# A change to a kernel

A Trainium2 kernel in raw Bass. Each change is traced through the code before it is run; then its result is given, and at the end why.

## The inputs

From the reference program:

~~~python
D_MODEL = 1024
BATCH = 1
SEQ = 256
DEPTH = 2
N_A = DEPTH // 2
N_B = DEPTH - N_A
N_DENSE = (DEPTH + 1) // 2
N_MOE = DEPTH // 2
HEAD_DIM = 128
N_HEADS_A = D_MODEL // HEAD_DIM
N_KV_HEADS_A = 2
GROUP_A = N_HEADS_A // N_KV_HEADS_A
N_IDX_HEADS = 8
IDX_DIM = 64
MAX_TOPK = 256
N_HEADS_B = D_MODEL // HEAD_DIM
ROPE_THETA = 500000.0
ROT_FRAC = 4
Q_BLOCK = 128
NORM_EPS = 1e-6
D_FF = 2816
N_EXPERTS = 8
TOP_K_EXPERTS = 2
A_Q = N_HEADS_A * HEAD_DIM
A_K = N_KV_HEADS_A * HEAD_DIM
A_V = N_KV_HEADS_A * HEAD_DIM
A_QI = N_IDX_HEADS * IDX_DIM
A_KI = IDX_DIM
A_WI = N_IDX_HEADS
A_IN = A_Q + A_K + A_V + A_QI + A_KI + A_WI
A_SPLITS = (A_Q, A_Q + A_K, A_Q + A_K + A_V, A_Q + A_K + A_V + A_QI, A_Q + A_K + A_V + A_QI + A_KI)
KV_B = 2 * N_HEADS_B * HEAD_DIM
kernel_name = "yoco_dsa_stickbreaking_moe_block"
_drawn_inputs = setup_inputs
def setup_inputs(seed: int = 0) -> dict:
    key = jax.random.key(seed)
    ks = iter(jax.random.split(key, 32))
    def w(shape, fan_in):
        return jax.random.normal(next(ks), shape, jnp.float32) * (fan_in ** -0.5)
    def gain(shape):
        return 1.0 + 0.02 * jax.random.normal(next(ks), shape, jnp.float32)
    return {
        "x": jax.random.normal(next(ks), (BATCH, SEQ, D_MODEL), jnp.float32),
        "a_norm_w": gain((N_A, D_MODEL)),
        "a_w_in": w((N_A, D_MODEL, A_IN), D_MODEL),
        "a_q_norm_w": gain((N_A, HEAD_DIM)),
        "a_k_norm_w": gain((N_A, HEAD_DIM)),
        "a_w_out": w((N_A, A_Q, D_MODEL), A_Q),
        "kv_norm_w": gain((D_MODEL,)),
        "kv_w": w((D_MODEL, KV_B), D_MODEL),
        "b_norm_w": gain((N_B, D_MODEL)),
        "b_w_q": w((N_B, D_MODEL, N_HEADS_B * HEAD_DIM), D_MODEL),
        "b_w_out": w((N_B, N_HEADS_B * HEAD_DIM, D_MODEL), N_HEADS_B * HEAD_DIM),
        "ffn_norm_w": gain((DEPTH, D_MODEL)),
        "dense_w_gate_up": w((N_DENSE, D_MODEL, 2 * D_FF), D_MODEL),
        "dense_w_down": w((N_DENSE, D_FF, D_MODEL), D_FF),
        "moe_router_w": w((N_MOE, D_MODEL, N_EXPERTS), D_MODEL),
        "moe_w_gate_up": w((N_MOE, N_EXPERTS, D_MODEL, 2 * D_FF), D_MODEL),
        "moe_w_down": w((N_MOE, N_EXPERTS, D_FF, D_MODEL), D_FF),
    }
def setup_inputs(seed=0):
    import zlib
    import numpy as np
    out = dict(_drawn_inputs(seed))
    spreads = {}
    factors = {'a_q_norm_w': 3.475, 'a_k_norm_w': 3.697, 'kv_norm_w': 2.736, 'b_norm_w': 3.362}
    for name, (base, spread) in spreads.items():
        noise = np.random.default_rng([zlib.crc32(name.encode()), seed]).standard_normal(out[name].shape)
        drawn = base * np.exp(spread * noise) if base else spread * noise
        out[name] = __import__('jax').numpy.asarray(drawn.astype(out[name].dtype))
    for name, factor in factors.items():
        out[name] = (out[name] * factor).astype(out[name].dtype)
    return out
~~~

## The kernel

This version passes the check below. Parts that the changes do not touch are left out, as marked.

~~~python
import concourse.bass as bass
from concourse import mybir
from concourse.alu_op_type import AluOpType as ALU
from contextlib import ExitStack
P = 128
TOK = 256
NT = TOK // P
DM = 1024
KD = DM // P
HD = 128
NH = 8
NKV = 2
GROUP = NH // NKV
IH, ID = 8, 64
# ... lines 15 to 20 left out
NEXP = 8
SLOTS = 96
CHUNKS = -(-TOK // SLOTS)
JOBS = NEXP * CHUNKS
# ... lines 25 to 31 left out
NO_SLOT = -1.0e4
K_ID, K_BEFORE, K_UPTO, K_ONES, K_IMASK, K_SLOT, K_COS, K_SIN = 0, 128, 256, 384, 512, 768, 864, 896
K_EPS, K_ROW, K_TOKEN = 928, 929, 945
K_HD_EPS = 947
K_END = 948
NORM_A, NORM_F0, NORM_F1, NORM_KV, NORM_B = range(5)
T_IN, T_OUT, T_DENSE = 0, 5, 7
T_BQ, T_BK, T_BV, T_BO = T_DENSE + STEPS, T_DENSE + STEPS + 2, T_DENSE + STEPS + 4, T_DENSE + STEPS + 6
T_MOE = T_BO + 2
E_COLS = (1024, 1024, 768)
GROUPS = len(E_COLS)
# ... lines 43 to 45 left out
def program(nc, x, a_norm_w, a_w_in, a_q_norm_w, a_k_norm_w, a_w_out, kv_norm_w, kv_w, b_norm_w,
            b_w_q, b_w_out, ffn_norm_w, dense_w_gate_up, dense_w_down, moe_router_w,
            moe_w_gate_up, moe_w_down, consts, out):
    f32, f32r, i32 = mybir.dt.float32, mybir.dt.float32r, mybir.dt.int32
# ... lines 50 to 52 left out
    with ctx:
        def sb(name, shape, dt=f32):
            return ctx.enter_context(nc.sbuf_tensor(name, shape, dt))
        def sem(name):
            return ctx.enter_context(nc.semaphore(name))
        up_ring = sb("up_ring", [P, RING, 4096])
        dn_ring = sb("dn_ring", [P, RING, 2048])
        with nc.sbuf_tensor("up_more0", [P, 4096], f32) as up_more0:
            pass
        up_hi = sb("up_hi", [P, 2, 2048], f32r)
        with nc.sbuf_tensor("up_more1", [P, 4096], f32) as up_more1:
            pass
        up_lo = sb("up_lo", [P, 2, 2048], f32r)
        with nc.sbuf_tensor("uT_in", [P, KD, TOK], f32) as uT_in:
            pass
        dn_hi = sb("dn_hi", [P, 2, DM], f32r)
        dn_lo = sb("dn_lo", [P, 2, DM], f32r)
        cst = sb("cst", [P, K_END])
        h = sb("h", [P, NT, DM])
        u = sb("u", [P, NT, DM])
        with nc.sbuf_tensor("e_mem", [P, 4096], f32) as e_mem:
            pass
        uT_hi = sb("uT_hi", [P, KD, TOK], f32r)
        uT_lo = sb("uT_lo", [P, KD, TOK], f32r)
        q_T = sb("q_T", [P, NH, TOK])
        hid_hi = sb("hid_hi", [P, 512], f32r)
        hid_lo = sb("hid_lo", [P, 512], f32r)
        work = sb("work", [P, 6 * 384])
        kT_a = sb("kT_a", [P, NKV, TOK])
        norm_rows = sb("norm_rows", [5 * KD, P])
        nw = sb("nw", [P, 5 * KD])
        qk_w = sb("qk_w", [P, 2, HD])
        router = sb("router", [P, KD, NEXP])
        mean_sq = sb("mean_sq", [P, 4, NT, 2])
        rs = sb("rs", [P, 4, NT])
        one_out = sb("one_out", [1, 1])
        qk_rs = sb("qk_rs", [P, NT, NH + NKV])
        q_table = sb("q_table", [P, 4, NT, 16])
        w_idx = sb("w_idx", [P, NT, IH])
        top8 = sb("top8", [P, NT, 8])
        soft = sb("soft", [P, 3, NT * NH])
        rt = sb("rt", [P, 10, NT, NEXP])
        slot_of = sb("slot_of", [P, NT, JOBS + 1])
        gate_of = sb("gate_of", [P, NT, JOBS + 1])
        n_last_job = sb("n_last_job", [P, 1], i32)
# ... lines 98 to 105 stand in the diff
        eps, hd_eps = cst[:, K_EPS:K_EPS + 1], cst[:, K_HD_EPS:K_HD_EPS + 1]
        slot_no = cst[:, K_SLOT:K_SLOT + SLOTS]
        expert_row = cst[:, K_ROW:K_ROW + NT * NEXP].rearrange("p (t e) -> p t e", t=NT)
        cos = cst[:, K_COS:K_COS + 32].rearrange("p (t f) -> p t f", t=NT)
        sin = cst[:, K_SIN:K_SIN + 32].rearrange("p (t f) -> p t f", t=NT)
        pj_rest = work[:, 0:NT * (A_IN - DM)].rearrange("p (t c) -> p t c", t=NT)
# ... lines 112 to 155 left out
        m_hid = e_mem[:, 0:768]
        m_pick = work[:, 1536:1536 + NT * SLOTS].rearrange("p (t c) -> p t c", t=NT)
        m_pickT = work[0:SLOTS, 1792:1792 + TOK]
        q_flat = q_T[:, :, :].rearrange("p h t -> p (h t)")
        h_T = q_T
        route_T = work[0:NEXP, 0:TOK]
        m_y = q_flat[0:SLOTS, 0:DM]
        m_u = q_flat[:, DM:DM + KD * SLOTS]
# ... lines 164 to 170 stand in the diff
        uT_bank = ((4, 5, 6, 7), (0, 1, 6, 7), (2, 3, 4, 5))
        bq_pair, bk_pair = (0, 3), (1, 2)
        gather_bank = (4, 5, 7, 3)
        bank = [pair[i // 2][:, 512 * (i % 2):512 * (i % 2) + 512] for i in range(8)]
        ident_in, consts_in, rows_in, qkw_in, router_in = (sem(n) for n in
# ... lines 176 to 182 left out
        up_h, up_l, up_used = sem("up_h"), sem("up_l"), sem("up_used")
# ... lines 184 to 202 left out
        bk_sb, bq_sb = sem("bk_sb"), sem("bq_sb")
# ... lines 204 to 213 left out
        e_pick, e_pickT, e_pickT_sb = sem("e_pick"), sem("e_pickT"), sem("e_pickT_sb")
        e_up_in = [sem(f"e_up_in{n}") for n in range(2)]
        e_gather, e_u, e_u_now = sem("e_gather"), sem("e_u"), sem("e_u_now")
        e_y_left = sem("e_y_left")
        e_scatter, e_added, out_done = sem("e_scatter"), sem("e_added"), sem("out_done")
        y_out, y_saved, tick_done, tick_last = sem("y_out"), sem("y_saved"), sem("tick_done"), sem("tick_last")
        y_zero, y_cleared = sem("y_zero"), sem("y_cleared")
# ... lines 221 to 227 stand in the diff
        def index_tile(half):
            return up_ring[:, half, 0:4 * I_COLS].rearrange("p (k c) -> p k c", k=4)
        def expert_slot(i):
            return i % E_UP % E_RING
        def expert_tile(i):
# ... lines 233 to 240 left out
        def ffn_up(s):
            return up_ring[:, s, :].rearrange("p (k g c) -> p k g c", k=KD, g=2)
        def ffn_dn(s):
            return dn_ring[:, s, :].rearrange("p (b n) -> p b n", b=2)
        def tile_part(m):
            for first in (T_OUT, T_BO):
                if 2 * first <= m < 2 * first + 4:
                    return first + m % 2, (m - 2 * first) // 2
# ... lines 249 to 251 left out
        def up_arrived(n):
            return 16 * sum(2 if T_DENSE <= m < T_DENSE + STEPS or m in (T_IN + 2, T_IN + 4) else 1 for m in range(n % RING, n + 1, RING))
        def dn_arrived(n):
            return 16 * (n // RING + 1)
        def job_arrived(first, i, k, before_jobs, transfers):
            slot = [(first + j) % RING for j in range(STEPS)]
# ... lines 258 to 275 left out
        THIRD = SLOTS // 3
# ... lines 277 to 284 left out
        def raw_piece(n, cols=512):
            tile, part = tile_part(n)
# ... lines 287 to 293 left out
        def _(sp):
            for t in range(NT):
                sp.dma_start(h[:, t, :], x[0, P * t:P * t + P, :]).then_inc(x_in[t], 16)
            def columns(n, w, *blocks):
                if n >= RING:
                    sp.wait_ge(*((up_used, 2 * (n - RING + 1)) if n - RING < T_OUT else (up_l, split_end(n - RING))))
                src = w.rearrange("(k p) c -> p k c", p=P)
                cols, at = sum(size for _, size in blocks), 0
                for c0, size in blocks:
                    sp.dma_start(up_tile(n, cols)[:, :, at:at + size], src[:, :, c0:c0 + size]).then_inc(up_in[n % RING], 16)
                    at += size
            for half, k0, k1, arrived in ((0, 0, 2, idx_first), (0, 2, 4, up_in[0]), (1, 0, 4, up_in[1])):
                rows = slice(512 * half + P * k0, 512 * half + P * k1)
                sp.dma_start(index_tile(half)[:, k0:k1, :],
                             a_w_in[0, rows, C_QI:C_QI + I_COLS].rearrange("(k p) c -> p k c", p=P)).then_inc(arrived, 16)
            sp.dma_start(cst[:, P:K_END], consts[:, P:K_END]).then_inc(consts_in, 16)
# ... lines 310 to 319 left out
            for i in range(STEPS + DN_LATE):
                if i < STEPS:
                    n = T_DENSE + i
                    sp.wait_ge(*((up_used, 2 * (n - RING + 1)) if n - RING < T_OUT else (up_l, split_end(n - RING))))
# ... lines 324 to 338 left out
            def expert_up(i, e):
                g, c0 = i // 4, sum(E_COLS[:i // 4])
                for part in range(2):
                    k = 4 * (i % 2) + 2 * part
                    src = eup[bass.ds(e, 1), :, k:k + 2, i % 4 // 2, c0:c0 + E_COLS[g]]
                    sp.dma_start(expert_cols(i)[:, 2 * part:2 * part + 2, :], src.rearrange("e p k c -> (e p) k c"))\
                      .then_inc(expert_in(i), 16)
            def expert_dn(m, e):
                s = (STEPS + m) % RING
                src = edn[bass.ds(e, 1), :, m, :]
                sp.dma_start(dn_ring[:, s, :], src.rearrange("e p c -> (e p) c")).then_inc(dn_in[s], 16)
# ... lines 350 to 359 left out
            sp.wait_ge(up_used, 2 * T_MOE)
            for i in range(RING, E_RING):
                expert_up(i, 0)
            def job(k, e, next_e, first=False, last=False):
                for i in range(E_RING, E_UP + E_RING):
                    if i < E_UP or not last:
                        sp.wait_ge(up_used, tile_done(i - E_RING, k))
# ... lines 367 to 375 left out
            last_job = sp.value_load(n_last_job[0:1, 0:1], min_val=NEXP - 1, max_val=JOBS - 1)
# ... lines 377 to 389 left out
        def _(pe):
# ... lines 391 to 429 left out
            pe.transpose(bank[0][:, 0:5 * KD], norm_rows[:, :], ident[0:5 * KD, 0:5 * KD]).then_inc(nw_ps, 1)
# ... lines 431 to 439 left out
            def project_split(j, half, t):
# ... lines 441 to 447 left out
                if t == 1:
                    mm.then_inc(up_used, 1)
                elif half == 1:
                    mm.then_inc(proj_ps, 1)
            def project(j, t, ks=range(KD)):
# ... lines 453 to 460 left out
                if ks[-1] == KD - 1:
                    mm.then_inc(up_used, 1)
# ... lines 463 to 471 left out
            def index_scores(t, heads, first_bank):
                keys = P * (t + 1)
                for n, i in enumerate(heads):
                    part = slice(ID * (i % 2), ID * (i % 2) + ID)
# ... lines 476 to 479 left out
            def heads_T(n, ps):
                src = k_raw if n == 0 else q_heads(n - 1)
# ... lines 482 to 485 left out
            def logits(g):
# ... lines 487 to 492 left out
                for b in range(n // per_bank):
                    part = ps[:, keys * per_bank * b:keys * per_bank * (b + 1)].rearrange("p (i s) -> p i s", i=per_bank)
# ... lines 495 to 515 left out
            for t in range(NT):
                index_products(0, t, (2, 3)).then_inc(up_used, 1)
            pe.wait_ge(up_in[1], up_arrived(1))
            for t in range(NT):
                index_products(1, t, range(4)).then_inc(up_used, 1)
# ... lines 521 to 565 left out
            for n in range(2 * T_OUT, 2 * T_OUT + 4):
# ... lines 567 to 582 left out
                mm.then_inc(up_used, 1)
            def columns_tokens(n, p0, c0s, second_half=None, uT_before=None):
# ... lines 585 to 594 left out
                mm.then_inc(up_used, 1)
# ... lines 596 to 647 left out
            def sticks_kept(j):
                pe.wait_ge(sp_done, j + 1)
                for i in range(2):
                    ps, src = bank[2 * (j % 3) + i], sp[j][:, i, :]
# ... lines 652 to 663 left out
            def values(m):
# ... lines 665 to 672 left out
                mm.then_inc(up_used, 1)
# ... lines 674 to 704 left out
            def keep_clock(n):
                for _ in range(n):
                    pe.matmul(bank[3], ident, cst[:, 0:512], start=True, stop=True)
# ... lines 708 to 710 left out
            for n in range(2 * T_BO, 2 * T_BO + 4):
                (_, part), half = tile_part(n), n % 2
# ... lines 713 to 715 left out
                for t in range(NT):
                    mm = token_columns(n, t, bank[2 * half + t], 512, 4 + 2 * part if half == 0 and t == 0 else None)
                    if t == 0 and part == 1:
# ... lines 719 to 724 left out
                mm.then_inc(up_used, 1)
# ... lines 726 to 732 left out
            for t in range(NT):
                pe.wait_ge((routeT_act, routeT_dve)[t], 1)
                mm = pe.transpose(bank[1][:, NEXP * t:NEXP * t + NEXP], route_T[:, P * t:P * t + P], ident[0:NEXP, 0:NEXP])
            mm.then_inc(route_ps, 1)
            keep_clock(2)
            pe.wait_ge(sel_done, 1)
            routed = rt[:, 5]
            pe.matmul(bank[6][:, 0:8], before, routed[:, 0, :], start=True, stop=True)
            pe.matmul(bank[6][:, 8:16], ones, routed[:, 0, :], start=True, stop=False)
            pe.matmul(bank[6][:, 8:16], before, routed[:, 1, :], start=False, stop=True).then_inc(rank_ps, 1)
# ... lines 743 to 755 stand in the diff
                    c = SLOTS * (k % 2)
                    for t in range(NT):
                        mm = pe.matmul(bank[gather_bank[k // 2]][:, c:c + SLOTS], h[:, t, P * k:P * k + P], m_pick[:, t, :],
# ... lines 759 to 770 stand in the diff
                return v[THIRD * place:THIRD * place + THIRD, :]
            def expert_up(k, i):
                job, tile = k + i // E_UP, i % E_UP
                g = tile // 4
                pe.wait_ge(expert_in(i), job_up_arrived(tile, job))
# ... lines 776 to 786 left out
                for j in range(4):
                    k_row = 4 * (tile % 2) + j
                    for n in range(3):
                        rows = m_u_now[:, SLOTS * k_row + THIRD * n:SLOTS * k_row + THIRD * n + THIRD]
                        for place in range(4):
                            out = part_of(ps, place)[:, 256 * n:256 * n + cols].rearrange("p (m c) -> p m c", c=64)
                            mm = on_third(out, rows, w[:, j, :, 64 * place:64 * place + 64], place,
                                          k_row == 0 and n != 1, k_row == KD - 1)
                mm.then_inc(up_used, 1)
            def hidden_third(m, f, n):
                g = m // 4
                block = 2 * (n * (hidden_cols(g) // 64) + m % 4) + f
                return m_hT[:, g, THIRD * block:THIRD * block + THIRD]
            def expert_dn(k, i):
# ... lines 801 to 808 left out
                def left(f):
                    start, stop = i == 0 and f == 0, i == STEPS - 1 and f == 1
                    for n in range(3):
                        on_third(part_of(bank[2], n), thirds[f][n], w[:, f, 0:512], n, start, stop)
                    for n in range(2):
                        mm = on_third(part_of(bank[2], 3)[:, 256 * n:256 * n + 256], thirds[f][n], w[:, f, 768:1024], 3,
                                      start and n == 0, stop)
                    return mm
                def right(f):
                    start, stop = i == 0 and f == 0, i == STEPS - 1 and f == 1
                    for n in range(3):
                        on_third(part_of(bank[3], n)[:, 0:256], thirds[f][n], w[:, f, 512:768], n, start, stop)
                    return on_third(part_of(bank[3], 3)[:, 0:256], thirds[f][2], w[:, f, 768:1024], 3, start, stop)
# ... lines 822 to 825 left out
                else:
                    left(0)
                    left(1).then_inc(dn_used, 1)
                    right(0)
                    right(1).then_inc(dn_used, 1)
# ... lines 831 to 844 stand in the diff
                if 0 <= i - E_DN_LATE < STEPS:
                    expert_dn(k, i - E_DN_LATE)
            def job(k, last=False):
                for i in range(FIRST, E_UP + FIRST):
                    iteration(k, i, last)
            def scatter_last(k):
                pe.wait_ge(e_pickT_sb, 1)
                pe.wait_ge(e_y_left, k + 1)
                for t in range(NT):
                    pe.matmul((pair[2], pair[0])[t][:, 0:512], m_pickT[:, P * t:P * t + P], m_y[:, 0:512], start=True, stop=True)\
# ... lines 855 to 857 left out
                for t in range(NT):
                    pe.matmul((pair[2], pair[0])[t][:, 512:1024], m_pickT[:, P * t:P * t + P], m_y[:, 512:1024], start=True, stop=True)\
# ... lines 860 to 866 left out
            last_job = pe.value_load(n_last_job[0:1, 0:1], min_val=NEXP - 1, max_val=JOBS - 1)
            with pe.If(last_job < NEXP):
                job(NEXP - 1, last=True)
                scatter_last(NEXP - 1)
            with pe.Else():
                with pe.Fori(NEXP - 1, JOBS - 1) as k:
                    job(k)
                job(last_job, last=True)
                scatter_last(last_job)
        @block.scalar
        def _(act):
            act.dma_start(cst[:, 0:P], consts[:, 0:P]).then_inc(ident_in, 16)
            for r, w in ((NORM_A, a_norm_w), (NORM_F0, ffn_norm_w), (NORM_KV, kv_norm_w.unsqueeze(0)), (NORM_B, b_norm_w)):
                n = KD * w.shape[0]
                act.dma_start(norm_rows[KD * r:KD * r + n, :], w.rearrange("l (k c) -> (l k) c", c=P)).then_inc(rows_in, 16)
            def copy(out_, in_, scale=1.0):
                return act.activation(out_, in_, ACT.Copy, scale=scale)
            def up_piece(n, unsplit=0):
                tile, part = tile_part(n)
                if part == 0:
                    act.wait_ge(up_in[tile % RING], up_arrived(tile))
                if n >= 2 * T_IN + 6:
                    act.wait_ge(up_used, n - 3 if n in (2 * T_OUT, 2 * T_OUT + 1) else n - 1)
                copy(buffer(up_hi, n, 2048), raw_piece(n)).then_inc(up_h, 1 + unsplit)
            def dn_piece(n):
# ... lines 892 to 895 left out
                copy(buffer(dn_hi, n, DM), ffn_dn((n // 2) % RING)[:, n % 2, :]).then_inc(dn_h, 1)
# ... lines 897 to 910 left out
            def roots(n):
                for t in range(NT):
                    act.wait_ge(ms_done, NT * n + t + 1)
                    act.activation(rs[:, n, t:t + 1], rs[:, n, t:t + 1], ACT.Sqrt).then_inc(root_done, 1)
# ... lines 915 to 939 left out
            def proj_copy(j, t):
                act.wait_ge(*((proj_ps, j - 1) if j < 4 and t == 0 else (up_used, 2 * j + t + 1)))
                cols = sum(size for _, size in IN_TILES[j])
                copy(in_rows[j][:, t, :], bank[(NT * j + t) % 4][:, 0:cols], rs[:, 0, t:t + 1]).then_inc(proj_sb, 1)
# ... lines 944 to 955 left out
            def query_roots(first, end):
                act.wait_ge(qk_ms, 4 if first == 0 else 6)
                act.activation(qk_rs[:, :, first:end], qk_rs[:, :, first:end], ACT.Sqrt, bias=hd_eps).then_inc(qk_root, 1)
            def relu_scores(n):
                act.wait_ge(idx_qk, n + 1)
                for odd in range(2):
                    ps = bank[(4, 6, 4)[n] + odd]
                    if n == 0:
                        dst, src = rel0[:, odd:8:2, :], ps.rearrange("p (i s) -> p i s", i=4)
                    else:
                        dst, src = rel1[:, 4 * (n - 1) + odd:4 * n:2, :], ps.rearrange("p (i s) -> p i s", i=2)
                    act.activation(dst, src, ACT.Relu, scale=ID ** -0.5).then_inc(rel_done, 1)
# ... lines 968 to 992 left out
            for t in range(NT):
                act.wait_ge(up_used, 3 + t)
# ... lines 995 to 1001 left out
            copy(kiT, bank[6][:, 0:TOK]).then_inc(idx_T_sb, 1)
# ... lines 1003 to 1071 left out
            act.wait_ge(up_used, 2 * T_BQ + 3)
# ... lines 1073 to 1075 left out
            act.wait_ge(up_used, 2 * T_BQ + 4)
# ... lines 1077 to 1082 left out
            def abs_exp(j):
                act.wait_ge(z_ps, j + 1)
                act.activation(sp[j], both_banks(pair[j % 3]), ACT.Abs).then_inc(z_abs, 1)
# ... lines 1086 to 1090 left out
            def stick_weights(j):
                act.wait_ge(kept_ps, j + 1)
                act.activation(att[:, 2 * j:2 * j + 2, :], both_banks(pair[j % 3]), ACT.Exp).then_inc(stick_done, 1)
            def values_copy(half):
                for t in range(NT):
                    if t == 0:
                        act.wait_ge(v_ps, half + 1)
                    else:
                        act.wait_ge(up_used, 2 * (T_BV + half + 1))
                    copy(v_b[:, t, 512 * half:512 * half + 512], bank[6 + t], rs[:, 2, t:t + 1]).then_inc(v_sb, 1)
# ... lines 1101 to 1142 left out
            def gathered(k):
                act.wait_ge(e_u, k + 1)
                act.wait_ge(up_used, tile_done(-1, k))
                copy(m_u_now, m_u).then_inc(e_u_now, 1)
            def silu_step(k, g, first=False):
                act.wait_ge(up_used, tile_done(4 * g + 1, k))
# ... lines 1149 to 1153 left out
            def result(k):
                act.wait_ge(dn_used, job_piece(STEPS, STEPS - 1, 1, k))
                act.wait_ge(y_saved, k + 1)
                copy(m_y[:, 0:512], bank[2][0:SLOTS, :]).then_inc(e_y_left, 1)
                copy(m_y[0:32, 768:1024], bank[2][96:128, 0:256])
                copy(m_y[32:64, 768:1024], bank[2][96:128, 256:512]).then_inc(e_y_act, 1)
            def iteration(k, i, last=False):
# ... lines 1161 to 1166 left out
                if i == 7 and last:
                    act.wait_ge(e_pickT, 1)
                    copy(m_pickT, bank[5][0:SLOTS, 0:TOK]).then_inc(e_pickT_sb, 1)
            def job(k, last=False):
                act.activation(one_out[:, :], ones[0:1, 0:1], ACT.Silu)
                for i in range(FIRST, E_UP + FIRST):
                    iteration(k, i, last)
            silu_step(0, 0, first=True)
# ... lines 1175 to 1177 left out
            last_job = act.value_load(n_last_job[0:1, 0:1], min_val=NEXP - 1, max_val=JOBS - 1)
            with act.If(last_job > NEXP - 1):
                with act.Fori(NEXP - 1, JOBS - 1) as k:
                    job(k)
            job(last_job, last=True)
        @block.gpsimd
        def _(pool):
            pool.wait_ge(ident_in, 16)
            pool.tensor_copy(ident_r, ident).then_inc(tables_set, 1)
            pool.wait_ge(consts_in, 16)
            pool.wait_ge(qkw_in, 32)
            for j, (angle, first) in enumerate(((cos, 0), (sin, 16), (cos, 16), (sin, 0))):
                pool.tensor_tensor(q_table[:, j], angle, qk_w[:, 0:1, first:first + 16].to_broadcast([P, NT, 16]), ALU.mult)
            pool.tensor_tensor(qk_w[:, 1, 32:HD], qk_w[:, 1, 32:HD], qk_w[:, 0, 32:HD], ALU.mult).then_inc(tables_set, 1)
# ... lines 1192 to 1199 stand in the diff
            pool.tensor_scalar(not_strict, upto, STRICT_BOUND, None, ALU.mult).then_inc(stick_consts, 1)
            steps = [0]
            def then_next(ins):
                steps[0] += 1
                ins.then_inc(row_step, 1)
                pool.wait_ge(row_step, steps[0])
            def folded(v):
                for n in (4, 2, 1):
# ... lines 1208 to 1219 stand in the diff
            then_next(pool.tensor_tensor(row, rank, expert_row, ALU.add))
            for c in range(1, CHUNKS):
                then_next(pool.tensor_scalar(spare, rank, SLOTS * c - NO_SLOT, float((NEXP - 1) * SLOTS), ALU.is_ge, ALU.mult))
                then_next(pool.tensor_tensor(row, row, spare, ALU.add))
            then_next(pool.tensor_scalar(second, second, 2.0, None, ALU.is_ge))
            then_next(pool.tensor_tensor(second, second, routed, ALU.mult))
            then_next(pool.tensor_tensor(spare, routed, second, ALU.subtract))
            then_next(pool.tensor_tensor(first_row, row, spare, ALU.mult))
# ... lines 1228 to 1234 stand in the diff
            then_next(pool.tensor_tensor(gate2, gate2, kept[:, :, 0:1], ALU.mult))
            then_next(pool.tensor_tensor(second_row, second_row, first_row, ALU.subtract))
            then_next(pool.tensor_tensor(second_row, second_row, kept[:, :, 0:1], ALU.mult))
# ... lines 1238 to 1247 stand in the diff
                pool.wait_ge(e_y_dve, k + 2)
                pool.dma_start(y_rows[bass.ds(k * SLOTS, SLOTS), :], m_y).then_inc(y_out, 16)
                pool.wait_ge(tick_done, k + 1)
                pool.wait_ge(y_out, 16 * k + 16)
                pool.tensor_tensor(tick, tick, tick, ALU.mult).then_inc(y_saved, 1)
            with pool.Fori(0, NEXP - 1) as k:
                save(k)
            last_job = pool.value_load(n_last_job[0:1, 0:1], min_val=NEXP - 1, max_val=JOBS - 1)
            with pool.If(last_job > NEXP - 1):
# ... lines 1257 to 1263 stand in the diff
                    .then_inc(y_in_first[t], 16)
            pool.wait_ge(up_used, tile_done(E_RING, last_job))
            pool.wait_ge(tick_last, 1)
            pool.tensor_tensor(tick, tick, tick, ALU.mult)
            for t in range(NT):
                pool.indirect_dma_start(y_second[:, t, :], None, y_rows, bass.IndirectOffsetOnAxis(rows_i[:, 1, t:t + 1], 0))\
                    .then_inc(y_in_second[t], 16)
        @block.vector
        def _(dve):
# ... lines 1273 to 1279 left out
            def rstd(n, t):
                dve.wait_ge(sumsq, 4 * n + NT + t + 1)
                dve.scalar_tensor_tensor(rs[:, n, t:t + 1], mean_sq[:, n, t, 0:1], EPS, mean_sq[:, n, t, 1:2], ALU.add, ALU.add)\
                   .then_inc(ms_done, 1)
                dve.wait_ge(root_done, NT * n + t + 1)
                return dve.reciprocal(rs[:, n, t:t + 1], rs[:, n, t:t + 1])
            def diagonal(n):
                for t in range(NT):
                    reads(mark(rstd(n, t)))
                    last = dve.tensor_scalar(rs_diag[:, P * t:P * t + P], ident, rs[:, n, t:t + 1], None, ALU.mult)
                last.then_inc(diag_done, 1)
            def widen(n):
                dve.wait_ge(wide_ps, n)
                if n == 2:
                    dve.tensor_scalar(rs_wide[:, 0, :], bank[7][:, 0:TOK], SCALE, None, ALU.mult)
                dve.tensor_copy(rs_wide[:, n - 1, :], bank[(6, 7)[n - 1]][:, 0:TOK]).then_inc(wide_done, 1)
# ... lines 1296 to 1299 left out
            def dn_piece(n):
                dve.wait_ge(dn_h, n + 1)
                dve.tensor_tensor(buffer(dn_lo, n, DM), ffn_dn((n // 2) % RING)[:, n % 2, :],
                                  buffer(dn_hi, n, DM).bitcast(f32), ALU.subtract).then_inc(dn_l, 1)
# ... lines 1304 to 1312 left out
            def output_part(n, ps):
                for part in range(2):
                    dve.wait_ge(o_h, 2 * n + part + 1)
# ... lines 1316 to 1318 left out
            def add_half(tile0, first_bank, res0, half):
                for t in range(NT):
                    if t == 0:
                        dve.wait_ge(res_ps, res0 + half + 1)
                    else:
                        dve.wait_ge(up_used, 2 * tile0 + 3 + half)
                    c = slice(512 * half, 512 * half + 512)
                    dve.tensor_tensor(h[:, t, c], h[:, t, c], bank[first_bank + 2 * half + t], ALU.add).then_inc(h_done, 1)
# ... lines 1327 to 1347 left out
            dve.tensor_copy(nw[:, :], bank[0][:, 0:5 * KD]).then_inc(nw_done, 1)
# ... lines 1349 to 1374 left out
            done = [0, 0]
# ... lines 1376 to 1387 left out
            def query_rstd(first, end):
                dve.wait_ge(qk_root, 2 if first == 0 else 3)
                dve.reciprocal(qk_rs[:, :, first:end], qk_rs[:, :, first:end]).then_inc(qk_rstd, 1)
# ... lines 1391 to 1481 left out
            for i in range(STEPS):
# ... lines 1483 to 1486 left out
                if i < STEPS - 1:
                    up_piece(2 * (T_DENSE + i + 1) + 1)
                gate, up = (pair[i % 2][:, :].rearrange("p (f c) -> p f c", f=2)[:, :, TOK * g:TOK * g + TOK] for g in range(2))
                dve.wait_ge(up_used, 2 * (T_DENSE + i + 1))
                if i >= 2:
                    dve.wait_ge(hid_raw, i - 1)
                dve.tensor_tensor(d_silu[:, i % 2], gate, rs_wide[:, 0:1, :].to_broadcast([P, 2, TOK]), ALU.mult)\
# ... lines 1494 to 1504 left out
            for half in range(2):
                for t in range(NT):
                    c = slice(512 * half, 512 * half + 512)
# ... lines 1508 to 1511 left out
                    dve.scalar_tensor_tensor(h[:, t, c], bank[4 + 2 * t + half], rs[:, 1, t:t + 1], h[:, t, c],
                                             ALU.mult, ALU.add).then_inc(h_done, 1)
# ... lines 1514 to 1518 left out
            up_piece(n + 2)
            def scaled_heads(dst, ps, factor=1):
                return dve.tensor_tensor(dst, ps[:, :].rearrange("p (i t) -> p i t", i=4),
                                         rs_wide[:, factor:factor + 1, :].to_broadcast([P, 4, TOK]), ALU.mult)
# ... lines 1523 to 1528 stand in the diff
            up_piece(n + 4)
            uT_half(3, 2, 1, NORM_KV)
            dve.wait_ge(up_used, 2 * (T_BQ + 2))
            scaled_heads(q_T[:, 4:8, :], pair[bq_pair[1]]).then_inc(bq_sb, 1)
            up_piece(n + 5)
            up_piece(n + 6)
            dve.wait_ge(up_used, 2 * (T_BK + 1))
            scaled_heads(kT_b[:, 0:4, :], pair[bk_pair[0]], 0).then_inc(bk_sb, 1)
            up_piece(n + 7)
            up_piece(n + 8)
            dve.wait_ge(up_used, 2 * (T_BK + 2))
            scaled_heads(kT_b[:, 4:8, :], pair[bk_pair[1]], 0).then_inc(bk_sb, 1)
# ... lines 1541 to 1543 left out
            def softplus(j):
                dve.wait_ge(z_log, j + 1)
                dve.scalar_tensor_tensor(sp[j], both_banks(pair[j % 3]), 0.0, sp[j], ALU.max, ALU.add).then_inc(sp_done, 1)
# ... lines 1547 to 1559 left out
            def stream_T(half):
                dve.wait_ge(hT_ps, 2 * half + 2)
                dve.tensor_copy(h_T[:, 4 * half:4 * half + 4, P:TOK], bank[5 + 2 * half].rearrange("p (j c) -> p j c", j=4))\
                   .then_inc(hT_dve, 1)
            dve.memset(slot_of[:, :, JOBS:JOBS + 1], NO_SLOT).then_inc(e_y_act, 1)
# ... lines 1565 to 1568 left out
            lg, gt, eq, rank, fits, routed, ex, gate = (rt[:, j] for j in range(8))
# ... lines 1570 to 1572 left out
            dve.tensor_copy(route_T[:, P:TOK], bank[2][0:NEXP, 0:P]).then_inc(routeT_dve, 1)
# ... lines 1574 to 1578 left out
            first, second = top8[:, :, 0:1], top8[:, :, 1:2]
            dve.tensor_tensor(misc[:, :, 0:1], first, second, ALU.is_gt)
            dve.tensor_tensor(gt, lg, second.to_broadcast(wide), ALU.is_gt)
            reads(mark(dve.tensor_tensor(eq, lg, second.to_broadcast(wide), ALU.is_equal)))
            for t in range(NT):
                dve.tensor_tensor_scan(rank[:, t, :], ones[:, 0:NEXP], eq[:, t, :], 0.0, ALU.mult, ALU.add)
            reads(mark(dve.tensor_scalar(misc[:, :, 1:2], misc[:, :, 0:1], -1.0, 2.0, ALU.mult, ALU.add)))
            reads(mark(dve.tensor_tensor(fits, rank, misc[:, :, 1:2].to_broadcast(wide), ALU.is_le)))
            reads(mark(dve.tensor_tensor(fits, fits, eq, ALU.mult)))
            dve.tensor_tensor(routed, fits, gt, ALU.add).then_inc(sel_done, 1)
# ... lines 1589 to 1592 left out
            dve.wait_ge(rank_ps, 1)
            ranks = bank[6][:, 0:NT * NEXP].rearrange("p (t e) -> p t e", t=NT)
            reads(mark(dve.tensor_scalar(rank, ranks, -NO_SLOT, None, ALU.add)))
            reads(mark(dve.tensor_tensor(rank, rank, routed, ALU.mult)))
            def pick(j):
# ... lines 1598 to 1606 stand in the diff
            for t in range(NT):
                last = dve.tensor_scalar(m_pick[:, t, :], slot_no, slot_of[:, t, 0:1], rs[:, 3, t:t + 1],
                                         ALU.is_equal, ALU.mult)
            last.then_inc(e_pick, 1)
            def first_slots(b):
                dve.wait_ge(*((first_gather, b + 1) if b < 3 else (e_gather, 1)))
                for k in (2 * b, 2 * b + 1):
                    c = slice(SLOTS * k, SLOTS * k + SLOTS)
                    e = dve.tensor_scalar(m_u_now[:, c], bank[gather_bank[b]][:, SLOTS * (k % 2):SLOTS * (k % 2) + SLOTS],
                                          nw[:, KD * NORM_F1 + k:KD * NORM_F1 + k + 1], None, ALU.mult)
                e.then_inc(first_u_dve, 1)
            first_slots(1)
            dve.wait_ge(total_ps, 1)
            dve.tensor_reduce(misc[:, 0, 5:6], bank[2][:, 2 * NEXP:3 * NEXP], AX.X, ALU.max)
            for t in range(NT):
                last = dve.tensor_scalar(misc[:, t, 2:3], first[:, t, :], rs[:, 3, t:t + 1], -1.0, ALU.mult, ALU.mult)
# ... lines 1623 to 1634 stand in the diff
            def add_scattered(k, half):
                for t in range(NT):
                    c = slice(512 * half, 512 * half + 512)
                    dve.wait_ge(e_scatter, NT * half + t + 1)
                    dve.scalar_tensor_tensor(h[:, t, c], (pair[2], pair[0])[t][:, c], gate_of[:, t, bass.ds(k + 1, 1)], h[:, t, c],
                                             ALU.mult, ALU.add).then_inc(e_added, 1)
            def hidden_step(k, g):
                cols = hidden_cols(g)
                dve.wait_ge(e_silu, group_done(g, k))
                dve.wait_ge(up_used, tile_done(4 * g + 3, k))
# ... lines 1645 to 1647 left out
                dve.transpose(m_hT[:, g, 0:3 * cols].rearrange("p (m b t) -> p m b t", b=2, t=THIRD),
                              m_hid[:, 0:3 * cols].rearrange("p (m c b) -> p m b c", b=2, c=THIRD)).then_inc(e_hT, 1)
            def result(k):
                dve.wait_ge(dn_used, job_piece(STEPS, STEPS, 0, k))
                dve.wait_ge(y_saved, k + 1)
                dve.tensor_copy(m_y[:, 512:768], bank[3][0:SLOTS, 0:256])
                dve.tensor_copy(m_y[64:96, 768:1024], bank[3][96:128, 0:256]).then_inc(e_y_dve, 1)
            def iteration(k, i, last=False):
                if i % 4 == 3 and i < E_UP:
# ... lines 1657 to 1667 stand in the diff
                    add_saved(y_in_first, y_first, 4, i - 7)
                if last and i in (9, 10):
                    add_saved(y_in_second, y_second, 5, i - 9)
            def job(k, last=False):
                for i in range(FIRST, E_UP + FIRST):
# ... lines 1673 to 1684 stand in the diff
                reads(mark(dve.tensor_reduce(misc[:, :, 3:4], ex, AX.X, ALU.add)))
                reads(mark(dve.reciprocal(misc[:, :, 4:5], misc[:, :, 3:4])))
                reads(mark(dve.tensor_tensor(gate, ex, misc[:, :, 4:5].to_broadcast(wide), ALU.mult)))
                for c in range(CHUNKS):
                    last = dve.tensor_copy(gate_of[:, :, 1 + NEXP * c:1 + NEXP * (c + 1)], gate)
# ... lines 1690 to 1694 left out
            last_job = dve.value_load(n_last_job[0:1, 0:1], min_val=NEXP - 1, max_val=JOBS - 1)
            with dve.If(last_job > NEXP - 1):
                with dve.Fori(NEXP - 1, JOBS - 1) as k:
                    job(k)
            job(last_job, last=True)
            add_scattered(last_job, 0)
            add_scattered(last_job, 1)
def shape_constants():
# ... lines 1703 to 1712 left out
    c[:, K_SLOT:K_SLOT + SLOTS] = np.arange(SLOTS)
    c[:, K_TOKEN:K_TOKEN + NT] = r[:, None] + P * np.arange(NT)
    c[:, K_ROW:K_ROW + NT * NEXP] = SLOTS * np.tile(np.arange(NEXP), NT)
    inv = np.float32(500000.0) ** (-np.arange(16, dtype=np.float32) * np.float32(2.0) / np.float32(32))
    angle = np.arange(TOK, dtype=np.float32)[:, None] * inv.astype(np.float32)[None, :]
# ... lines 1718 to 1735 left out
~~~

## The check

Each version is built for the chip and then run in the instruction-level simulator with its race detector on. The run must end, and the outputs must be finite and agree with the reference within bounds. A version can fail by a data race, a semaphore race, a deadlock, NaN or inf, wrong values, a read of memory that it has not written, or a refusal by the build. The simulator fills memory that was never written with NaN and refuses most reads of bytes that still belong to an earlier tile. The race detector takes semaphore waits and drains, with what follows from them, as order. Queue order serves between TensorE's matmuls and transposes, except in the row-tile case below; on another engine it does not order a compute instruction's write after an earlier compute instruction's read, whatever the distance. It also counts as data races, when nothing orders them, two engines on one PSUM bank and 32-partition quadrant, reads included; two matmuls from different row tiles of one tiling mode into one bank and quadrant; and two Pool instructions in which different Q7 cores both read or both write the same 16 partitions, the cores being counted from each operand's start partition. A wait on an engine's compute instruction covers its earlier compute instructions. Most reads of SBUF or PSUM bytes last written under another tensor's name are refused, padding included.

## Change 1, to the kernel above

~~~diff
--- before.py
+++ after.py
@@ -98,8 +98,8 @@
         rows_f = sb("rows_f", [P, 8, NT, NEXP])
         rows_i = sb("rows_i", [P, 2, NT], i32)
         tick = sb("tick", [1, 1])[:, :]
-        slot_token = sb("slot_token", [SLOTS, 1], i32)
-        u_rows = nc.dram_tensor("u_rows", (TOK, DM), f32, kind="Internal").ap()
+        rows_x = sb("rows_x", [P, 2, NT], i32)
+        x_rows = nc.dram_tensor("x_rows", (JOBS * SLOTS, DM), f32, kind="Internal").ap()
         y_rows = nc.dram_tensor("y_rows", (JOBS * SLOTS, DM), f32, kind="Internal").ap()
         ident, before, upto = cst[:, K_ID:K_ID + P], cst[:, K_BEFORE:K_BEFORE + P], cst[:, K_UPTO:K_UPTO + P]
         ones, imask = cst[:, K_ONES:K_ONES + P], cst[:, K_IMASK:K_IMASK + 2 * P]
@@ -164,7 +164,8 @@
         m_u_now = work[:, 768:768 + KD * SLOTS]
         m_hT = e_mem[:, 768:768 + GROUPS * 768].rearrange("p (g c) -> p g c", g=GROUPS)
         y_first = u
-        m_x = u[0:SLOTS, 0, :]
+        m_x = u[:, 0, 0:768]
+        m_xT = e_mem[:, 768 + GROUPS * 768:2 * 768 + GROUPS * 768]
         y_second = up_ring[:, T_MOE % RING, 0:NT * DM].rearrange("p (t c) -> p t c", t=NT)
         pair = [ctx.enter_context(nc.psum_tensor(f"pair{i}", [P, 1024], f32)) for i in range(4)]
         gate_ps, up_ps = pair[0], pair[3]
@@ -221,7 +222,7 @@
         y_in_first = [sem(f"y_in_first{t}") for t in range(NT)]
         y_in_second = [sem(f"y_in_second{t}") for t in range(NT)]
         row_step = sem("row_step")
-        u_ready, u_out, m_x_in, e_token_ps, e_token = (sem(n) for n in ("u_ready", "u_out", "m_x_in", "e_token_ps", "e_token"))
+        u_ready, x_cleared, x_out, m_x_in, x_free = (sem(n) for n in ("u_ready", "x_cleared", "x_out", "m_x_in", "x_free"))
         block = ctx.enter_context(nc.Block())
         def up_tile(n, cols=512):
             return up_ring[:, n % RING, 0:KD * cols].rearrange("p (k c) -> p k c", k=KD)
@@ -743,13 +744,6 @@
             pe.matmul(bank[2][:, 16:24], ones, routed[:, 0, :], start=True, stop=False)
             pe.matmul(bank[2][:, 16:24], ones, routed[:, 1, :], start=False, stop=True).then_inc(total_ps, 1)
             keep_clock(1)
-            def slot_tokens(j):
-                pe.wait_ge(e_pick, j + 1)
-                for t in range(NT):
-                    for n in range(3):
-                        mm = on_third(bank[4][THIRD * n:THIRD * n + THIRD, 0:1], m_pick[:, t, THIRD * n:THIRD * n + THIRD],
-                                      cst[:, K_TOKEN + t:K_TOKEN + t + 1], n, t == 0, t == NT - 1)
-                mm.then_inc(e_token_ps, 1)
             def gather_first():
                 pe.wait_ge(e_pick, 1)
                 for k in range(KD):
@@ -759,12 +753,6 @@
                                        start=(t == 0), stop=(t == NT - 1))
                     if k % 2 == 1:
                         mm.then_inc(first_gather if k < KD - 1 else e_gather, 1)
-            def gather(j):
-                pe.wait_ge(m_x_in, 16 * j)
-                for b in range(KD):
-                    c = SLOTS * (b % 4)
-                    mm = pe.transpose(bank[4 + b // 4][:, c:c + SLOTS], m_x[:, P * b:P * b + P], ident[0:SLOTS, 0:SLOTS])
-                mm.then_inc(e_gather, 1)
             def on_third(out, a, w, place, start, stop):
                 return pe.matmul(out, a, w, start=start, stop=stop, tile_position=(0, THIRD * place), skip_group_check=True)
             def part_of(v, place):
@@ -831,14 +819,8 @@
             def iteration(k, i, last=False):
                 if i < E_UP or not last:
                     expert_up(k, i)
-                if i == 5 and not last:
-                    pe.wait_ge(e_u, k + 1)
-                    slot_tokens(k + 1)
-                if i == 8 and not last:
-                    gather(k + 1)
                 if i == 6 and last:
-                    pe.wait_ge(e_pick, k + 1)
-                    pe.wait_ge(e_u, k + 1)
+                    pe.wait_ge(e_pick, 2)
                     for t in range(NT):
                         mm = pe.transpose(bank[5][0:SLOTS, P * t:P * t + P], m_pick[:, t, :], ident)
                     mm.then_inc(e_pickT, 1)
@@ -1192,8 +1174,13 @@
             pool.wait_ge(logits_ps, 6)
             pool.memset(m_y, 0.0).then_inc(y_zero, 1)
             pool.wait_ge(y_zero, 1)
-            pool.dma_start(y_rows[(NEXP - 1) * SLOTS:, :].rearrange("(j s) c -> s j c", s=SLOTS),
-                           m_y.unsqueeze(1).to_broadcast([SLOTS, JOBS - NEXP + 1, DM])).then_inc(y_cleared, 16)
+            pool.wait_ge(up_used, 2 * (T_DENSE + 3))
+            def clear(rows, first, end, done):
+                pool.dma_start(rows[first * SLOTS:end * SLOTS, :].rearrange("(j s) c -> s j c", s=SLOTS),
+                               m_y.unsqueeze(1).to_broadcast([SLOTS, end - first, DM])).then_inc(done, 16)
+            clear(y_rows, NEXP - 1, JOBS, y_cleared)
+            clear(x_rows, 1, 12, x_cleared)
+            clear(x_rows, 12, JOBS, x_cleared)
             pool.wait_ge(dn_used, 2 * STEPS)
             pool.memset(minus_ones, -1.0)
             pool.tensor_copy(ident_r, ident).then_inc(stick_consts, 1)
@@ -1208,12 +1195,12 @@
                     then_next(pool.tensor_tensor(v[:, :, 0:n], v[:, :, 0:n], v[:, :, n:2 * n], ALU.add))
                 return v[:, :, 0:1]
             pool.memset(tick, 0.0).then_inc(y_saved, 1)
-            for t in range(NT):
-                pool.wait_ge(u_ready, t + 1)
-                pool.dma_start(u_rows[P * t:P * t + P, :], u[:, t, :]).then_inc(u_out, 16)
             def fetch(j):
-                pool.indirect_dma_start(m_x, None, u_rows, bass.IndirectOffsetOnAxis(slot_token[:, 0:1], 0)).then_inc(m_x_in, 16)
-            pool.wait_ge(u_out, 16 * NT)
+                for place in range(4):
+                    part = slice(THIRD * place, THIRD * place + THIRD)
+                    src = x_rows[bass.ds(j * SLOTS, SLOTS), 256 * place:256 * place + 256]
+                    pool.dma_start(m_x[part, :].rearrange("t (n c) -> t n c", n=3),
+                                   src.rearrange("(n t) c -> t n c", n=3)).then_inc(m_x_in, 16)
             pool.wait_ge(jobs_known, 1)
             rank, routed, gate, misc = rt[:, 3], rt[:, 5], rt[:, 7], rt[:, 9]
             row, second, first_row, second_row, gate1, gate2, kept, spare = (rows_f[:, j] for j in range(8))
@@ -1228,7 +1215,16 @@
             then_next(pool.tensor_tensor(second_row, row, second, ALU.mult))
             then_next(pool.tensor_tensor(gate1, gate, spare, ALU.mult))
             then_next(pool.tensor_tensor(gate2, gate, second, ALU.mult))
-            first_row, second_row, gate1, gate2 = (folded(v) for v in (first_row, second_row, gate1, gate2))
+            first_row, second_row = (folded(v) for v in (first_row, second_row))
+            then_next(pool.tensor_scalar(rows_x[:, 0, :].unsqueeze(2), first_row, NO_SLOT, None, ALU.add))
+            then_next(pool.tensor_scalar(rows_x[:, 1, :].unsqueeze(2), second_row, NO_SLOT, None, ALU.add))
+            pool.wait_ge(u_ready, NT)
+            pool.wait_ge(x_cleared, 32)
+            for which in range(2):
+                for t in range(NT):
+                    pool.indirect_dma_start(x_rows, bass.IndirectOffsetOnAxis(rows_x[:, which, t:t + 1], 0), u[:, t, :], None)\
+                        .then_inc(x_out, 16)
+            gate1, gate2 = (folded(v) for v in (gate1, gate2))
             then_next(pool.tensor_scalar(spare[:, 0, 0:1], misc[:, 0, 6:7], float(SLOTS), float((NEXP - 1) * SLOTS) - NO_SLOT,
                                          ALU.mult, ALU.add))
             then_next(pool.tensor_scalar(kept[:, :, 0:1], second_row, spare[:, 0, 0:1], None, ALU.is_lt))
@@ -1238,10 +1234,10 @@
             then_next(pool.tensor_tensor(second_row, second_row, first_row, ALU.add))
             then_next(pool.tensor_scalar(rows_i[:, 0, :].unsqueeze(2), first_row, NO_SLOT, None, ALU.add))
             then_next(pool.tensor_scalar(rows_i[:, 1, :].unsqueeze(2), second_row, NO_SLOT, None, ALU.add))
+            pool.wait_ge(x_out, 16 * 2 * NT)
             def save(k):
                 pool.wait_ge(y_saved, k + 1)
-                pool.wait_ge(e_gather, k + 1)
-                pool.wait_ge(e_token, k + 1)
+                pool.wait_ge(x_free, k + 1)
                 pool.tensor_tensor(tick, tick, tick, ALU.mult).then_inc(tick_done, 1)
                 fetch(k + 1)
                 pool.wait_ge(e_y_act, k + 2)
@@ -1257,7 +1253,7 @@
                 with pool.Fori(NEXP - 1, JOBS - 1) as k:
                     save(k)
             pool.wait_ge(y_saved, last_job + 1)
-            pool.wait_ge(e_gather, last_job + 1)
+            pool.wait_ge(x_free, last_job + 1)
             pool.tensor_tensor(tick, tick, tick, ALU.mult).then_inc(tick_last, 1)
             for t in range(NT):
                 pool.indirect_dma_start(y_first[:, t, :], None, y_rows, bass.IndirectOffsetOnAxis(rows_i[:, 0, t:t + 1], 0))\
@@ -1523,6 +1519,7 @@
             widen(2)
             dve.wait_ge(wide_done, 2)
             dve.wait_ge(y_cleared, 16)
+            dve.wait_ge(x_cleared, 32)
             scaled_heads(q_T[:, 0:4, :], pair[bq_pair[0]]).then_inc(bq_sb, 1)
             up_piece(n + 3)
             uT_half(3, 2, 0, NORM_KV)
@@ -1598,9 +1595,6 @@
                 for t in range(NT):
                     last = dve.tensor_scalar(m_pick[:, t, :], slot_no, slot_of[:, t, bass.ds(j, 1)], None, ALU.is_equal)
                 last.then_inc(e_pick, 1)
-            def tokens_known(j):
-                dve.wait_ge(e_token_ps, j)
-                dve.tensor_copy(slot_token[:, 0:1], bank[4][0:SLOTS, 0:1]).then_inc(e_token, 1)
             slots = [dve.tensor_scalar(slot_of[:, :, NEXP * c:NEXP * (c + 1)], rank, NO_SLOT - SLOTS * c, None, ALU.add)
                      for c in range(CHUNKS)]
             reads(mark(slots[-1]))
@@ -1623,12 +1617,14 @@
             last.then_inc(route_top, 1)
             first_slots(3)
             def gathered(k):
-                dve.wait_ge(e_gather, k + 1)
+                dve.wait_ge(m_x_in, 64 * k)
+                dve.transpose(m_xT.rearrange("p (b t) -> p b t", t=THIRD), m_x.rearrange("p (b c) -> p b c", c=THIRD))\
+                   .then_inc(x_free, 1)
+                dve.wait_ge(x_free, k + 1)
                 dve.wait_ge(e_u_now, k)
-                w = nw[:, KD * NORM_F1:KD * (NORM_F1 + 1)].rearrange("p (b j) -> p b j", b=2).unsqueeze(3)\
-                    .to_broadcast([P, 2, 4, SLOTS])
-                src = pair[2][:, :].rearrange("p (b c) -> p b c", b=2)[:, :, 0:4 * SLOTS].rearrange("p b (j c) -> p b j c", j=4)
-                dve.tensor_tensor(m_u.rearrange("p (b j c) -> p b j c", b=2, j=4), src, w, ALU.mult).then_inc(e_u, 1)
+                w = nw[:, KD * NORM_F1:KD * (NORM_F1 + 1)].unsqueeze(1).unsqueeze(3).to_broadcast([P, 3, KD, THIRD])
+                dve.tensor_tensor(m_u.rearrange("p (k n t) -> p n k t", n=3, t=THIRD),
+                                  m_xT.rearrange("p (n k t) -> p n k t", n=3, t=THIRD), w, ALU.mult).then_inc(e_u, 1)
             def add_saved(rows_in, rows, which, t):
                 dve.wait_ge(rows_in[t], 16)
                 reads(mark(dve.scalar_tensor_tensor(h[:, t, :], rows[:, t, :], rows_f[:, which, t, 0:1], h[:, t, :], ALU.mult, ALU.add)))
@@ -1657,11 +1653,9 @@
                     hidden_step(k, i // 4)
                 if i == STEPS - 1 + E_DN_LATE:
                     result(k)
-                if i == 3 and not last:
-                    dve.wait_ge(e_gather, k + 1)
-                    pick(k + 1)
-                if i == 6 and not last:
-                    tokens_known(k + 1)
+                if i == 3 and last:
+                    dve.wait_ge(e_gather, 1)
+                    pick(k)
                 if i == 9 and not last:
                     gathered(k + 1)
                 if last and i in (7, 8):
@@ -1673,12 +1667,15 @@
                     iteration(k, i, last)
             def late_routing():
                 for t in range(NT):
-                    dve.tensor_scalar(u[:, t, :], h[:, t, :], rs[:, 3, t:t + 1], None, ALU.mult).then_inc(u_ready, 1)
+                    dve.tensor_scalar(u[:, t, :].rearrange("p (q k c) -> p k q c", q=4, c=THIRD),
+                                      h[:, t, :].rearrange("p (k q c) -> p k q c", q=4, c=THIRD),
+                                      rs[:, 3, t:t + 1], None, ALU.mult).then_inc(u_ready, 1)
                 dve.wait_ge(first_u_dve, 2)
                 reads(mark(dve.tensor_scalar(misc[:, 0, 6:7], misc[:, 0, 5:6], float(SLOTS), float(JOBS - NEXP),
                                              ALU.is_gt, ALU.mult)))
                 for t in range(NT):
-                    dve.tensor_tensor_scan(rows_f[:, 1, t, :], ones[:, 0:NEXP], routed[:, t, :], 0.0, ALU.mult, ALU.add)
+                    last = dve.tensor_tensor_scan(rows_f[:, 1, t, :], ones[:, 0:NEXP], routed[:, t, :], 0.0, ALU.mult, ALU.add)
+                last.then_inc(x_free, 1)
                 dve.tensor_scalar(n_last_job[:, :], misc[:, 0, 6:7], float(NEXP - 1), None, ALU.add).then_inc(e_u, 1)
                 dve.wait_ge(route_exp, 1)
                 reads(mark(dve.tensor_tensor(ex, ex, routed, ALU.mult)))
~~~

### Trace

1. The hunks in order.
 - Names: `slot_token` and `u_rows` go. `rows_x` [P,2,NT] i32 and DRAM `x_rows` (2304 x 1024) come.
 - Views: `m_x` becomes u[:,0,0:768], and `m_xT` is e_mem[:,3072:3840].
 - Semaphores: five names replaced by five.
 - PE: `slot_tokens` and `gather` go, with their uses of banks 4 and 5. The last job waits `e_pick` 2.
 - Pool: three clears, a strided `fetch`, four scatters, and `x_free` in place of `e_gather`/`e_token`.
 - DVE: an `x_cleared` wait, transpose-based `gathered`, `pick` only in the last job, and a permuted `u`.

2. Clears. `clear(x_rows, 1, 12)` and `clear(x_rows, 12, JOBS)` write jobs 1..23 from the zeroed `m_y`, with JOBS = 8*3 = 24. Job 0 stays uncleared, but the first fetch is `fetch(0 + 1)`, so job 0's rows are never read. `m_y` lies in q_T, and DVE overwrites q_T only after `dve.wait_ge(x_cleared, 32)`, the full count of both DMAs. Could the new `up_used` wait, 2*(T_DENSE+3), hang? Pool's next printed wait is `dn_used, 2 * STEPS`, later in the same dense layer, so the new wait asks for nothing later. Closed.

3. Scatter indices. `rank` carries +1e4 on routed entries, so `first_row + NO_SLOT` is the row. Rank 96 of expert e gives 96 + 96e + 672 = 96(e+8), the start of job e+8. Rank 255 lands in chunk 2 at slot 63. The largest row is below 2304. `rows_x` is taken after folding and before `kept` replaces second rows, so it holds true second rows, and all rows are distinct. This matters because the Trainium skill's DMA page says duplicate scatter indices within one DMA keep one writer; none occur. Both `rows_x` writes go through `then_next`, which waits for completion. The operand order is destination, offset, source, None, which suits a scatter.

4. Order around the scatter. Before it come `u_ready` NT (both DVE writes of u) and `x_cleared` 32. After it, `pool.wait_ge(x_out, 16 * 2 * NT)` = 64 covers four DMAs and precedes the first `save`. The fetch therefore neither reads x_rows early nor overwrites u while a scatter reads it.

5. Layout. u column 256q+32k+c holds h column 128k+32q+c. Fetch place q takes columns 256q..256q+255 of 96 rows, so m_x[32q+t, 256n+32k+c] is slot 32n+t, feature 128k+32q+c. Destination and source shapes are both [32,3,256]. Transposing 24 blocks of 32x32 gives m_xT[32q+c, 256n+32k+t]. The product writes m_u[p, 96k+32n+t], which is feature 128k+p of slot 32n+t; `expert_up` reads `SLOTS * k_row + THIRD * n`, the same order. The weight view [P,3,8,32] repeats over n and t, giving nw for k. The rs factor is in u. Operands have three free dims. The VectorE page allows only 32x32 block transposes, which is what this needs; `hidden_step` already transposes this dtype.

6. Counts. `fetch` raises `m_x_in` by 64. `gathered(1)` waits 64, `gathered(2)` waits 128. `x_free` is 1 after `late_routing`, 2 after the transpose in gathered(1), and j+1 after gathered(j). save(0) waits 1, save(1) waits 2, save(6) waits 7. The tail waits last_job+1, reached in gathered(last_job), before `y_first` overwrites u. Only DVE raises `x_free`. Fetch k+1 cannot start before the transpose that passed 64k, so no later increment fills an earlier wait.

7. Is there a cycle between Pool and DVE? save(k) issues `fetch(k + 1)` before waiting `e_y_act`/`e_y_dve` k+2. DVE at i = 9 needs that fetch, which needs only y_saved k+1 and x_free k+1, from the previous job. In job 0 it needs the routing chain, fed before the loop. No cycle is seen.

8. m_xT hazards. The transpose writes it and `dve.wait_ge(x_free, k + 1)` precedes the read, which is needed since the VectorE page says its DRAIN does not protect read-after-write. Does the next transpose overwrite m_xT while the previous product still reads? The transpose stands before the `e_u_now` wait, so that line does not help. However, product k raises `e_u` to k+1; ACT's `gathered(k)` waits it, and ACT's later silu raises `e_silu`, which DVE's `hidden_step(k, 0)` waits before it reaches gathered(k+1). That chain orders it.

9. m_xT space. e_mem aliases uT_hi and uT_lo, 4096 words in all. m_hid ends at 768 and m_hT at 3072; m_xT ends at 3840, so it is disjoint from them. The bytes are rewritten under e_mem before being read. The projections reading uT_lo precede the expert tiles whose `up_used` DVE has waited. Uses of e_mem in lines 112 to 155 are not printed.

10. Pick. The inline pick sets `e_pick` 1. At i = 3 of the last job, `dve.wait_ge(e_gather, 1)` puts the rewrite of m_pick after `gather_first`, and `pick(k)` uses slot_of column k, as `pick(k+1)` did one job earlier. PE at i = 6 waits 2. DVE's i = 3 step needs only tile 3, issued earlier, so there is no cycle. If last_job is 7 the same two picks occur.

11. Removed waits. PE's `e_u` waits protected banks 4 and 5 from DVE's old read. Bank 5 now has only `first_slots(1)` as earlier reader, whose m_u_now columns PE's job 0 consumes; the last-job transpose is far behind. Scatter to pair[2]'s second half follows `e_pickT_sb`. The h writes at i = 7 follow `e_gather` 1. Lines 776 to 786 are not printed; nothing visible needs `e_gather` beyond 1.

12. Late routing. u's write has [P,8,4,32] on both sides, legal for SBUF. `x_free` on the last scan is a new increment, with no printed wait confused by it. SBUF growth is a few bytes, and the semaphore count is unchanged.

13. Weighing. No certain fault emerges. The riskiest new access is the fetch into u after the scatters read it, closed by `pool.wait_ge(x_out, 16 * 2 * NT)` and, per job, by `x_free`. Remaining doubt is in unprinted lines and in how the detector treats four indirect scatters to one tensor. The forecast is a pass.

Verdict before the run: it passes the check (chance of passing: 80 in 100).

### Result

The version passed the check. It also gave the right result on a Trainium2 chip.

## Why change 1 passed

A near version failed with a data race:

~~~text
RaceCondition: Single-core race (core 0)
WRITE(q_T) without proper synchronization with prior op READ(q_T) that updates x_cleared to 16, but this WRITE only waited on x_cleared >= 0. The prior op is SDMA packets on SWDGE queue 0 (qPoolDynamic) engines 0,1,2,3,4,5,6,7,8,9,10,11,12,13,14,15 (#1 on engine 0).
Prior Instruction I-12582 :  PL DMACopy out=[dt.float32@x_rows_set+98304:[[1024, 96], [98304, 11], [1, 1024]]] in=[dt.float32@q_T_set:[[2048, 96], [0, 11], [1, 1024]]] queue=qPoolDynamic mode=Copy oob_is_err=True cce_op=AluOpType.bypass single_packet=False ant_dge_precooked=False  update:S[x_cleared]+=16
[cut]
~~~

From that version to this one:

~~~diff
--- before.py
+++ after.py
@@ -1520,4 +1520,5 @@
             dve.wait_ge(wide_done, 2)
             dve.wait_ge(y_cleared, 16)
+            dve.wait_ge(x_cleared, 32)
             scaled_heads(q_T[:, 0:4, :], pair[bq_pair[0]]).then_inc(bq_sb, 1)
             up_piece(n + 3)
~~~

The easiest place to break is the source of the new clears. `clear(x_rows, 1, 12, x_cleared)` and `clear(x_rows, 12, JOBS, x_cleared)` read the zeros in `m_y`, which lies in `q_T`. DVE later writes the queries there with `scaled_heads(q_T[:, 0:4, :], ...)`. The line that keeps it right is `dve.wait_ge(x_cleared, 32)`: two DMAs at 16 each, so 32 is both complete.

The near version differs by that line alone. Its message names I-12582, a `DMACopy` reading `q_T` into `x_rows` at offset 98304 = 96 x 1024 with 11 jobs. That is the clear of jobs 1 to 11. The write "only waited on x_cleared >= 0"; the message as cut does not print it, but it is likely the first `scaled_heads`. The second clear reads the same bytes without a wait there too; the message as cut does not show whether it is reported as well.

`dve.wait_ge(y_cleared, 16)` stood in both versions and covers only the DMA into `y_rows`. The deciding rule is that the engine that overwrites a DMA's source must be ordered after the end of that DMA, for example by a wait for its full completion count; by the skill's DMA page, a smaller count does not show that it has finished. Without the wait, queries could reach `x_rows` in place of zeros.

The trace in hindsight. The forecast was right. Step 2 decided it: it tied the overwrite of `m_y` to `dve.wait_ge(x_cleared, 32)`, the exact line the near version lacks. Step 13 instead ranked the fetch into `u` as riskiest; the passing run includes it, but no run shown takes its waits away.

Step 11 is false in "Bank 5 now has only `first_slots(1)` as earlier reader": `stream_T(0)` reads `bank[5 + 2 * half]`, which is bank 5, and the dense output reads `bank[4 + 2 * t + half]`, bank 5 at t = 0, half = 1. Both belong to stages before the gather.

Step 8's chain rests on left-out lines: where ACT calls `gathered` and raises `e_silu`. Steps 9 and 11 say that theirs are partly unprinted. The pass settles the doubt about how the detector takes the four scatters.

To carry over. When a change adds DMAs that read a buffer another engine later overwrites, check that the overwriting engine is ordered after the end of every such DMA, for example by a wait for its full count, made there or by an engine that then signals it; a wait on an earlier DMA from the same source does not cover them.
